# A change to a kernel

A Trainium2 kernel in raw Bass. Each change is traced through the code before it is run; then its result is given, and at the end why.

## The inputs

From the reference program:

~~~python
D_MODEL = 1024
BATCH = 1
SEQ = 256
DEPTH = 1
D_PLE = 256
D_ATTN = D_MODEL // 2
HEAD_DIM = 64
N_ATTN_HEADS = D_ATTN // HEAD_DIM
D_POOL = D_MODEL - D_ATTN
POOL_WINDOWS = (2, 4, 8, 16)
N_POOL_GROUPS = len(POOL_WINDOWS)
POOL_GROUP_DIM = D_POOL // N_POOL_GROUPS
D_MIX = D_ATTN + D_POOL
D_IN_PROJ = 3 * D_ATTN + D_POOL
MOBA_BLOCK = 256
MOBA_TOPK = 3
Q_CHUNK = 64
REL_BUCKETS = 32
REL_MAX_DIST = 128
N_EXPERT_GROUPS = 4
EXPERTS_PER_GROUP = 8
D_EXPERT = 512
TOP_K_INNER = 2
RMS_EPS = 1e-6
kernel_name = "hymba_moba_pool_hiermoe_block"
_drawn_inputs = setup_inputs
def setup_inputs(seed: int = 0) -> dict:
    key = jax.random.key(seed)
    ks = jax.random.split(key, 24)
    f32 = jnp.float32
    nrm = lambda k, shape, s: jax.random.normal(k, shape, f32) * s
    L, G, E = DEPTH, N_EXPERT_GROUPS, EXPERTS_PER_GROUP
    return {
        "x": nrm(ks[0], (BATCH, SEQ, D_MODEL), 1.0),
        "p": nrm(ks[1], (DEPTH, BATCH, SEQ, D_PLE), 1.0),
        "g_mix": 1.0 + nrm(ks[2], (L, D_MODEL), 0.05),
        "w_in": nrm(ks[3], (L, D_MODEL, D_IN_PROJ), D_MODEL ** -0.5),
        "w_pool": nrm(ks[4], (L, N_POOL_GROUPS, POOL_GROUP_DIM, POOL_GROUP_DIM), POOL_GROUP_DIM ** -0.5),
        "pool_scale": 1.0 + nrm(ks[5], (L, D_POOL), 0.1),
        "w_out": nrm(ks[6], (L, D_MIX, D_MODEL), D_MIX ** -0.5),
        "rel_bias": nrm(ks[7], (REL_BUCKETS, N_ATTN_HEADS), 0.5),
        "g_ffn": 1.0 + nrm(ks[8], (L, D_MODEL), 0.05),
        "w_r1": nrm(ks[9], (L, D_MODEL, G), D_MODEL ** -0.5),
        "b_r1": nrm(ks[10], (L, G), 0.01),
        "w_r2": nrm(ks[11], (L, G, D_MODEL, E), D_MODEL ** -0.5),
        "b_r2": nrm(ks[12], (L, G, E), 0.01),
        "w_gate": nrm(ks[13], (L, G, E, D_MODEL, D_EXPERT), D_MODEL ** -0.5),
        "w_up": nrm(ks[14], (L, G, E, D_MODEL, D_EXPERT), D_MODEL ** -0.5),
        "w_down": nrm(ks[15], (L, G, E, D_EXPERT, D_MODEL), D_EXPERT ** -0.5),
        "g_ple": 1.0 + nrm(ks[16], (L, D_MODEL), 0.05),
        "w_ple_proj": nrm(ks[17], (L, D_PLE, D_MODEL), D_PLE ** -0.5),
        "w_ple_gate": nrm(ks[18], (L, D_MODEL, D_MODEL), D_MODEL ** -0.5),
        "g_final": 1.0 + nrm(ks[19], (D_MODEL,), 0.05),
    }
def setup_inputs(seed=0):
    import zlib
    import numpy as np
    out = dict(_drawn_inputs(seed))
    spreads = {}
    factors = {'b_r1': 8.0, 'b_r2': 3.13, 'g_ple': 7.163}
    for name, (base, spread) in spreads.items():
        noise = np.random.default_rng([zlib.crc32(name.encode()), seed]).standard_normal(out[name].shape)
        drawn = base * np.exp(spread * noise) if base else spread * noise
        out[name] = __import__('jax').numpy.asarray(drawn.astype(out[name].dtype))
    for name, factor in factors.items():
        out[name] = (out[name] * factor).astype(out[name].dtype)
    return out
~~~

## The kernel

This version passes the check below. Parts that the changes do not touch are left out, as marked.

~~~python
from contextlib import ExitStack
import numpy as np
import concourse.bass as bass
from concourse import mybir
F32 = mybir.dt.float32
I32 = mybir.dt.int32
ALU = mybir.AluOpType
ACT = mybir.ActivationFunctionType
AX = mybir.AxisListType.X
P = 128
SEQ = 256
TILES = SEQ // P
D = 1024
HEADS, HEAD_DIM = 8, 64
D_ATTN = HEADS * HEAD_DIM
GROUPS, GROUP_EXPERTS, D_EXPERT = 4, 8, 512
EXPERTS = GROUPS * GROUP_EXPERTS
QUAD = 4
SLOTS = 32
QUADS_PER_STEP = 2
STEPS = EXPERTS // QUAD // QUADS_PER_STEP
PASSES = SEQ // SLOTS
D_PLE = 256
POOL_WINDOWS = (2, 4, 8, 16)
POOL_GROUPS = len(POOL_WINDOWS)
PAD = 16
BUCKETS, MAX_DIST = 32, 128
EPS = 1e-6
MASKED = -1e30
RING = 8
UNIT = 4096
W_IN_UNITS, W_OUT_UNITS, QUAD_UNITS = 4, 2, 12
EARLY = (4, 2, 6)
FIRST_EXPERT_UNIT = W_IN_UNITS + W_OUT_UNITS - len(EARLY)
STEP_UNITS = QUADS_PER_STEP * QUAD_UNITS
STEP_USES = STEP_UNITS // RING
EXPERT_UNITS = STEPS * STEP_UNITS
BIAS_ROW = 384
NO_SLOT = 1000.0
PIECES = ((0, 0, 512, 0), (0, 512, 1024, 1), (1, 0, 512, 2), (1, 512, 768, 3), (1, 768, 1024, 0))
PLE_BANKS = ((4, 5), (6, 4))
C_IDENT, C_FLIP, C_EARLIER, C_ONES, C_SLOT, C_FIRST, C_EDGE = 0, 128, 256, 384, 512, 544, 576
C_KEPT = C_EDGE + POOL_GROUPS * PAD
def layer_kernel(nc, a, out):
    with ExitStack() as ctx:
        def sbuf(name, cols, dt=F32, rows=P):
            return ctx.enter_context(nc.sbuf_tensor(name, [rows, cols], dt))
        def sem(name):
            return ctx.enter_context(nc.semaphore(name))
        ring = ctx.enter_context(nc.sbuf_tensor("ring", [P, RING, UNIT], F32))
        x_sb = ctx.enter_context(nc.sbuf_tensor("x_sb", [P, TILES, D], F32))
        h_sb = ctx.enter_context(nc.sbuf_tensor("h_sb", [P, TILES, D], F32))
        hT = ctx.enter_context(nc.sbuf_tensor("hT", [P, 8, SEQ], F32))
        qk_area = sbuf("qk_area", 2048)
        v_area = sbuf("v_area", 1024)
        bias_area = sbuf("bias_area", 2048)
        pool_area = sbuf("pool_area", 2816 + 512)
        attn_area = sbuf("attn_area", 2304)
        gains = ctx.enter_context(nc.sbuf_tensor("gains", [P, 3, 8], F32))
        g_final = sbuf("g_final_sb", D)
        consts = sbuf("consts", C_KEPT)
        w_pool = ctx.enter_context(nc.sbuf_tensor("w_pool_sb", [P, POOL_GROUPS, P], F32))
        pool_scale = sbuf("pool_scale_sb", POOL_GROUPS)
        router = ctx.enter_context(nc.sbuf_tensor("router", [P, 8, GROUPS + EXPERTS], F32))
        router_bias = sbuf("router_bias", GROUPS + EXPERTS)
        rel_bias = sbuf("rel_bias_sb", HEADS, rows=BUCKETS)
        eps = sbuf("eps", 1)
        warm = sbuf("warm", 16)
        sum_sq = sbuf("sum_sq", 16)
        base = sbuf("base", 8)
        root = sbuf("root", 8)
        rstd = sbuf("rstd", 8)
        row_max = ctx.enter_context(nc.sbuf_tensor("row_max", [P, HEADS, TILES], F32))
        neg_max = ctx.enter_context(nc.sbuf_tensor("neg_max", [P, HEADS, TILES], F32))
        row_sum = ctx.enter_context(nc.sbuf_tensor("row_sum", [P, TILES, HEADS], F32))
        row_inv = ctx.enter_context(nc.sbuf_tensor("row_inv", [P, TILES, HEADS], F32))
        routing = sbuf("routing", 12 * TILES * EXPERTS)
        tiny = ctx.enter_context(nc.sbuf_tensor("tiny", [P, 16, TILES], F32))
        ranks = ctx.enter_context(nc.sbuf_tensor("ranks", [P, TILES, EXPERTS], F32))
        most = tiny[:, 15, 0:1]
        most_int = sbuf("most_int", 1, I32)
        ident = consts[:, C_IDENT:C_IDENT + P]
        flip = consts[:, C_FLIP:C_FLIP + P]
        earlier = consts[:, C_EARLIER:C_EARLIER + P]
        ones = consts[:, C_ONES:C_ONES + P]
        slot_no = consts[:, C_SLOT:C_SLOT + SLOTS]
        first = consts[:, C_FIRST:C_FIRST + EXPERTS]
        edge = consts[:, C_EDGE:C_KEPT].rearrange("p (g t) -> p g t", g=POOL_GROUPS)
        small = routing[:, :].rearrange("p (i t e) -> p i t e", i=12, t=TILES)
        r1_sb = routing[:, 0:32].rearrange("p (i c g) -> p i c g", i=4, c=2)
# ... lines 91 to 106 left out
        hiddenT = bias_area[:, 1536:2048].rearrange("p (c s) -> p c s", c=4)
        width = POOL_GROUPS * (SEQ + PAD)
        u_pad, sum_a, sum_b = (pool_area[:, i * width:(i + 1) * width].rearrange("p (g t) -> p g t", g=POOL_GROUPS)
                               for i in range(3))
        select = pool_area[:, 0:256].rearrange("p (t e s) -> p t e s", t=TILES, e=QUAD)
# ... lines 112 to 119 left out
             [w_pool[:, :, :].rearrange("p g n -> p (g n)"), pool_area[:, 2816:3328]]]]
        scores = [attn_area[:, 384 * i:384 * i + 384] for i in range(2)]
        probs = [attn_area[:, 768 + 384 * i:768 + 384 * i + 384] for i in range(2)]
        probsT = [attn_area[:, 1536 + 384 * i:1536 + 384 * i + 384] for i in range(2)]
        silu = attn_area[:, 0:512]
        scratch = attn_area[:, 0:1024]
        pT = attn_area[:, 1536:2048].rearrange("p (c t) -> p c t", c=2)
        p_sb = h_sb[:, 0, 512:1024].rearrange("p (t n) -> p t n", t=TILES)
        gateT = bias_area[:, :].rearrange("p (c t) -> p c t", c=8)
        mixT = hT
        psum = ctx.enter_context(nc.psum_tensor("psum", [P, 8, 512], F32))
        bias_dram = nc.dram_tensor("bias_by_distance", [HEADS, BIAS_ROW], F32, kind="Internal").ap()
        x_in = [sem(f"x_in{t}") for t in range(TILES)]
        ident_in, consts_in, early_in, gains_in, later_gains_in = map(
            sem, ("ident_in", "consts_in", "early_in", "gains_in", "later_gains_in"))
        small_in, route_in = sem("small_in"), sem("route_in")
        bias_out, bias_in, tail_in, p_in, w_ple_in, out_done = map(
            sem, ("bias_out", "bias_in", "tail_in", "p_in", "w_ple_in", "out_done"))
        slot_in = [sem(f"slot_in{s}") for s in range(RING)]
        more_in = [sem(f"more_in{s}") for s in range(RING)]
        ring_free, more_free = sem("ring_free"), sem("more_free")
        vec = sem("vector_step")
        squared, squared_vec, based, rooted, inverted, normed = map(
            sem, ("squared", "squared_vec", "based", "rooted", "inverted", "normed"))
        scaled = [sem(f"scaled{t}") for t in range(TILES)]
        turned_ps, turned_act, turned_vec = map(sem, ("turned_ps", "turned_act", "turned_vec"))
        summed, filler_ready = sem("summed"), sem("filler_ready")
        bias_ps, bias_row_ready = map(sem, ("bias_ps", "bias_row_ready"))
        z_ps, z_act, z_vec = map(sem, ("z_ps", "z_act", "z_vec"))
        pooled, pool_step, pool_ps, pool_done, padded = map(
            sem, ("pooled", "pool_step", "pool_ps", "pool_done", "padded"))
        router_ready = sem("router_ready")
        scores_ps, scored, exped, probs_ps, probs_sb = map(
            sem, ("scores_ps", "scored", "exped", "probs_ps", "probs_sb"))
        attn_ps, attn_sb, attnT_ps, attnT_sb, mix_ps = map(
            sem, ("attn_ps", "attn_sb", "attnT_ps", "attnT_sb", "mix_ps"))
        logitsT_ps, logitsT_sb, logits_ps, exp_in, exp_out, chosen, rank_ps, routed = map(
            sem, ("logitsT_ps", "logitsT_sb", "logits_ps", "exp_in", "exp_out", "chosen", "rank_ps", "routed"))
        pT_ps, pT_sb, ple_ps, ple_sb = map(sem, ("pT_ps", "pT_sb", "ple_ps", "ple_sb"))
        open_ps, opened, final_x, gained, final_out, final_out_act = map(
            sem, ("gate_logits_ps", "gate_opened", "final_x", "gained", "final_out", "final_out_act"))
        names = ("selected", "sel_ready", "gath_ps", "xT_act", "xT_vec", "scat_ps", "scat_sb", "gate_ps", "silu_ready", "up_ps",
                 "hid_ready", "hidT_ps", "hidT_sb", "down_ps", "down_act", "down_vec", "scattered")
        early_in_0, early_in_1, early_in_2, early_in_3 = (sem(f"early_unit_in{i}") for i in range(4))
        x_added, copied_act = sem("x_added"), sem("copied_act")
        main_s = {n: sem("m_" + n) for n in names}
        more_s = {n: sem("o_" + n) for n in names}
        next_ranks = sem("next_ranks")
        w_in = a["w_in"][0].rearrange("(i p c) n -> i p (c n)", i=W_IN_UNITS, c=2)
        w_out = a["w_out"][0].rearrange("(i c p) n -> i p c n", i=W_OUT_UNITS, c=4)
        w_ple_gate = a["w_ple_gate"][0].rearrange("(j i p c) n -> j p i (c n)", j=2, i=2, c=2)
        w_ple = a["w_ple_proj"][0].rearrange("(c p) n -> p c n", p=P)
        w_gate, w_up = (a[n][0].rearrange("g (q e) (i p c) f -> (g q) i p e (c f)", e=QUAD, p=P, c=2)
                        for n in ("w_gate", "w_up"))
        w_down = a["w_down"][0].rearrange("g (q e) (i p) n -> (g q) i p e n", e=QUAD, p=P)
        x_dram = a["x"][0].rearrange("(t p) n -> t p n", p=P)
        out_dram = out[0].rearrange("(t p) n -> t p n", p=P)
        p_dram = a["p"][0, 0].rearrange("(t p) n -> p t n", p=P)
        def ring_position(u, first_quad):
            return FIRST_EXPERT_UNIT + u + (sum(early > u for early in EARLY) if first_quad else 0)
        def load_early(queue, which, experts, arrived):
            kind, part = divmod(EARLY[which], 4)
            for e in experts:
                places = early_place[which][e]
                n = 1024 // len(places)
                for i, place in enumerate(places):
                    queue.dma_start(place, (w_gate, w_up)[kind][0, part][:, e, n * i:n * i + n]).then_inc(arrived, 16)
        def broadcast(row):
            return row.rearrange("(o n) -> o n", o=1).broadcast_to([P, row.shape[0]])
        def unit(slot):
            return ring[:, slot, :]
        def expert_unit(slot):
            return unit(slot).rearrange("p (e n) -> p e n", e=QUAD)
        def squares(which, t):
            return 4 * which + 2 * t - (2 if which else 0)
        def sum_column(which, t, part):
            return 2 if part == 2 else 4 * which + 2 * t + part
        def half_of(v, t, half):
            return v[:, t, 512 * half:512 * half + 512]
        block = ctx.enter_context(nc.Block())
        @block.sync
        def _(sp):
            for t in range(TILES):
                sp.dma_start(x_sb[:, t, :], x_dram[t]).then_inc(x_in[t], 16)
            sp.dma_start(ident, a["consts"][:, 0:P]).then_inc(ident_in, 16)
            with nc.allow_non_contiguous_dma(reason="512 pairs of values"):
                sp.dma_start(gains[:, 0, :].rearrange("p (i c) -> p i c", c=2),
                             a["g_mix"][0].rearrange("(i p c) -> p i c", i=4, c=2)).then_inc(gains_in, 16)
            sp.sem_inc(ring_free, RING)
            def load_w_in(i):
                sp.dma_start(unit(i), w_in[i]).then_inc(slot_in[i], 16)
            load_w_in(0)
            sp.dma_start(consts[:, P:], a["consts"][:, P:C_KEPT]).then_inc(consts_in, 16)
            sp.dma_start(v_area[0:BUCKETS, 0:SEQ], a["consts"][0:BUCKETS, C_KEPT:]).then_inc(early_in, 16)
            sp.dma_start(rel_bias[:, :], a["rel_bias"]).then_inc(early_in, 16)
            for i in range(1, W_IN_UNITS):
                load_w_in(i)
            sp.dma_start(w_pool[:, :, :], a["w_pool"][0].rearrange("g c d -> c g d")).then_inc(small_in, 16)
            with nc.allow_non_contiguous_dma(reason="512 single values"):
                sp.dma_start(pool_scale[:, :], a["pool_scale"][0].rearrange("(g d) -> d g", d=P)).then_inc(small_in, 16)
                sp.dma_start(r1_sb, a["w_r1"][0].rearrange("(i p c) g -> p i c g", i=4, c=2)).then_inc(route_in, 16)
                for g in range(GROUPS):
                    sp.dma_start(r2_sb[:, g, :, :], a["w_r2"][0, g].rearrange("(i p c) e -> p i (c e)", i=4, c=2)
                                 ).then_inc(route_in, 16)
                sp.dma_start(router_bias[:, 0:GROUPS], broadcast(a["b_r1"][0])).then_inc(route_in, 16)
                sp.dma_start(router_bias[:, GROUPS:], broadcast(a["b_r2"][0].rearrange("g e -> (g e)"))
                             ).then_inc(route_in, 16)
                for which, name in ((1, "g_ffn"), (2, "g_ple")):
                    sp.dma_start(gains[:, which, :].rearrange("p (i c) -> p i c", c=2),
                                 a[name][0].rearrange("(i p c) -> p i c", i=4, c=2)).then_inc(later_gains_in, 16)
            sp.wait_ge(bias_in, 16)
            for i in range(W_OUT_UNITS):
                s = W_IN_UNITS + i
                sp.dma_start(unit(s).rearrange("p (c n) -> p c n", c=4), w_out[1 - i]).then_inc(slot_in[s], 16)
            def load_step(step, quad0, arrived, free, base, units=range(STEP_UNITS), first_quad=False):
                for u in units:
                    q, i = divmod(u, QUAD_UNITS)
                    kind, part = divmod(i, 4)
                    w = (w_gate, w_up, w_down)[kind]
                    position = ring_position(u, first_quad)
                    sp.wait_ge(free, step * STEP_UNITS + position - base + 1)
                    sp.dma_start(expert_unit(position % RING), w[bass.ds(quad0 + q, 1), part][0]
                                 ).then_inc(arrived[position % RING], 16)
            in_ring = [u for u in range(STEP_UNITS) if u not in EARLY]
            load_step(0, 0, slot_in, ring_free, 0, in_ring[:RING], True)
            sp.wait_ge(squared, squares(1, 1) + 2)
            load_early(sp, 1, (0,), early_in_1)
            sp.wait_ge(logitsT_ps, 1)
            load_early(sp, 1, (2,), early_in_1)
            sp.wait_ge(ple_ps, 2 * TILES)
            load_early(sp, 1, (1, 3), early_in_1)
            for t in range(TILES):
                sp.wait_ge(x_added, 2 * t + 2)
                load_early(sp, 2, (t,), early_in_3)
            load_step(0, 0, slot_in, ring_free, 0, in_ring[RING:], True)
            with sp.Fori(1, STEPS) as step:
                load_step(step, step * QUADS_PER_STEP, slot_in, ring_free, 0)
            sp.wait_ge(routed, 1)
            with sp.If(sp.value_load(most_int[0:1, 0:1], min_val=0, max_val=SEQ) > SLOTS):
# ... lines 259 to 264 left out
            for i in range(2):
                n = FIRST_EXPERT_UNIT + EXPERT_UNITS + i
                sp.wait_ge(ring_free, n + 1)
                sp.dma_start(unit(n % RING).rearrange("p (i n) -> p i n", i=2), w_ple_gate[i]
                             ).then_inc(slot_in[n % RING], 16)
            for t in range(TILES):
                for half in range(2):
# ... lines 272 to 276 left out
        def _(act):
            warmed = [0]
            def load_table(func):
                i = warmed[0]
                warmed[0] += 1
                act.activation(warm[:, i:i + 1], eps[:, 0:1], func)
            def square(which, t, part, source, ready, at):
                act.wait_ge(ready, at)
                n = squares(which, t) + part
                if n:
                    act.wait_ge(squared, n)
                column = sum_column(which, t, part)
                act.activation(scratch[:, 0:source.shape[1]], source, ACT.Square,
                               accum_out=sum_sq[:, column:column + 1]).then_inc(squared, 1)
# ... lines 291 to 303 left out
            def by_gain(which, dest, bank):
                for c in range(4):
                    last = act.activation(dest[:, c, :], psum[:, bank, P * c:P * c + P], ACT.Copy,
                                          scale=gains[:, which, c:c + 1])
                return last
            def turned_out(which, t, bank, dest):
                act.wait_ge(turned_ps, 4 * which + 2 * t + 1)
                by_gain(which, dest[:, 0:4, t * P:(t + 1) * P], bank).then_inc(turned_act, 1)
            act.wait_ge(vec, 1)
            load_table(ACT.Sqrt)
# ... lines 314 to 331 left out
            def exponents(h):
                act.wait_ge(scored, h + 1)
                if h >= 2:
                    act.wait_ge(probs_ps, h - 1)
                for t in range(TILES):
                    lo, hi = (0, 128) if t == 0 else (128, 384)
                    act.activation(probs[h % 2][:, lo:hi], scores[h % 2][:, lo:hi], ACT.Exp,
                                   bias=neg_max[:, h, t:t + 1], accum_out=row_sum[:, t, h:h + 1]).then_inc(exped, 1)
            def head_pair_out(pair):
                act.wait_ge(attnT_ps, pair + 1)
                act.copy(mixT[:, pair, :], psum[:, 7, 256:512]).then_inc(attnT_sb, 1)
            exponents(0)
            exponents(1)
            act.wait_ge(z_ps, 8)
            act.copy(v_sb[:, 1, :], psum[:, 7, :]).then_inc(z_act, 1)
            for h in range(HEADS):
# ... lines 348 to 352 left out
                act.copy(probsT[h % 2], psum[:, 6, 0:384]).then_inc(probs_sb, 1)
                if h % 2 == 0 and h >= 2:
                    head_pair_out(h // 2 - 1)
            load_table(ACT.Sqrt)
# ... lines 357 to 360 left out
            def ple_out(t, half):
                act.wait_ge(ple_ps, 2 * t + half + 1)
                act.copy(ple[t][:, 512 * half:512 * half + 512], psum[:, PLE_BANKS[t][half], :]).then_inc(ple_sb, 1)
            act.wait_ge(later_gains_in, 32)
            for t in range(TILES):
# ... lines 366 to 385 left out
            def moe_step(step, s):
                for q in range(QUADS_PER_STEP):
                    n = step * QUADS_PER_STEP + q
                    act.wait_ge(s["gath_ps"], n * 2 + 1)
                    by_gain(1, xT[:, 0:4, :], 6).then_inc(s["xT_act"], 1)
                    act.wait_ge(s["gate_ps"], n + 1)
                    act.activation(silu, psum[:, 4, :], ACT.Silu).then_inc(s["silu_ready"], 1)
                    act.wait_ge(s["hidT_ps"], n + 1)
                    act.copy(hiddenT[:, :, :], psum[:, 4, :].rearrange("p (c s) -> p c s", c=4)
                             ).then_inc(s["hidT_sb"], 1)
                    act.wait_ge(s["down_ps"], n + 1)
                    act.copy(down_sb[:, 0:512], psum[:, 6, :]).then_inc(s["down_act"], 1)
# ... lines 398 to 434 left out
        def _(pool):
            pool.memset(pool_area[:, 0:3 * width].rearrange("p (g t) -> p g t", g=3 * POOL_GROUPS)[:, :, 0:PAD], 0.0
                        ).then_inc(padded, 1)
            pool.wait_ge(bias_row_ready, 2)
            pool.dma_start(bias_dram[:, :], bias_row).then_inc(bias_out, 16)
            pool.wait_ge(bias_out, 16)
# ... lines 441 to 454 left out
            for stage, w in enumerate(POOL_WINDOWS):
# ... lines 456 to 466 left out
                source, dest = dest, (sum_b if dest is sum_a else sum_a)
            pool.wait_ge(pool_ps, POOL_GROUPS)
            load_early(pool, 0, (0, 1), early_in_0)
            pool.wait_ge(scored, HEADS)
# ... lines 471 to 476 left out
        def _(dve):
            steps = [0]
            def done(ins):
                steps[0] += 1
                ins.then_inc(vec, 1)
                dve.wait_ge(vec, steps[0])
            dve.memset(filler, 0.0).then_inc(filler_ready, 1)
            done(dve.memset(eps[:, :], EPS))
            dve.memset(bias_row[:, SEQ:BIAS_ROW], MASKED).then_inc(bias_row_ready, 1)
            def base_of(which, t):
                c = 2 * which + t
                dve.wait_ge(squared, squares(which, t) + 1)
                dve.tensor_scalar(base[:, c:c + 1], sum_sq[:, 2 * c:2 * c + 1], 1.0 / D, EPS, ALU.mult, ALU.add
                                  ).then_inc(based, 1)
            def invert(which, t):
                c = 2 * which + t
                dve.wait_ge(rooted, c + 1)
                dve.reciprocal(rstd[:, c:c + 1], root[:, c:c + 1]).then_inc(inverted, 1)
                dve.wait_ge(inverted, c + 1)
                return rstd[:, c:c + 1]
            def by_gain(which, dest, bank):
                return dve.tensor_tensor(dest, psum[:, bank, :].rearrange("p (c s) -> p c s", c=4),
                                         gains[:, which, 4:8].unsqueeze(2).broadcast_to([P, 4, P]), ALU.mult)
            def turned_out(which, t, bank, dest):
                dve.wait_ge(turned_ps, 4 * which + 2 * t + 2)
                by_gain(which, dest[:, 4:8, t * P:(t + 1) * P], bank).then_inc(turned_vec, 1)
            dve.wait_ge(x_in[1], 16)
            dve.tensor_tensor_reduce(h_sb[:, 1, :], x_sb[:, 1, :], x_sb[:, 1, :], 1.0, 0.0, ALU.mult, ALU.add,
# ... lines 505 to 513 left out
            dve.wait_ge(bias_ps, 1)
            dve.tensor_copy(bias_row[:, 0:SEQ], psum[0:HEADS, 7, 0:SEQ]).then_inc(bias_row_ready, 1)
            for b in range(2):
                dve.wait_ge(z_ps, 2 * b + 3)
# ... lines 518 to 523 left out
            def biased(h):
                dve.wait_ge(scores_ps, h + 1)
                if h >= 2:
                    dve.wait_ge(exped, 2 * (h - 1))
                for t in range(TILES):
                    lo, hi = (0, 128) if t == 0 else (128, 384)
                    done(dve.tensor_tensor_reduce(scores[h % 2][:, lo:hi], psum[:, 4 + h % 2, lo:hi],
                                                  bias_of[:, h, 256 - (hi - lo):256], 1.0, 3 * MASKED, ALU.add,
                                                  ALU.max, row_max[:, h, t:t + 1]))
                dve.tensor_scalar(neg_max[:, h, :], row_max[:, h, :], -1.0, None, ALU.mult).then_inc(scored, 1)
# ... lines 534 to 538 left out
            dve.wait_ge(small_in, 32)
            for g in range(POOL_GROUPS):
                dve.wait_ge(pool_ps, 2 * (g // 2) + 2)
                dve.tensor_scalar(mixT[:, 4 + g, :], psum[:, g // 2, 256 * (g % 2):256 * (g % 2) + 256],
# ... lines 543 to 570 left out
            def row(i):
                return small[:, i, :, :]
            def spread(v, n):
                return v.unsqueeze(2).broadcast_to([P, TILES, n])
# ... lines 575 to 584 left out
            group_logits, expert_logits = logits[:, :, 0:GROUPS], logits[:, :, GROUPS:GROUPS + EXPERTS]
            def one_hot(values, n, top, dest, scratch, inverse=False):
                done(dve.tensor_reduce(top, values, AX, ALU.max))
                done(dve.tensor_tensor(dest, values, spread(top, n), ALU.is_equal))
                done(dve.tensor_tensor(dest, dest, first[:, 0:n].unsqueeze(1).broadcast_to([P, TILES, n]), ALU.mult))
                done(dve.tensor_reduce(scratch, dest, AX, ALU.max))
                done(dve.tensor_tensor(dest, dest, spread(scratch, n), ALU.not_equal if inverse else ALU.is_equal))
# ... lines 592 to 627 left out
            done(dve.tensor_reduce(most, psum[:, 7, 64:96], AX, ALU.max))
            def moe_step(step, quad0, s, moved_on=None, first_quad=False):
                if moved_on is not None:
                    dve.wait_ge(next_ranks, moved_on)
                for q in range(QUADS_PER_STEP):
                    n = step * QUADS_PER_STEP + q
                    e0 = (quad0 + q) * QUAD
                    def of_quad(v):
                        return v[:, :, bass.ds(e0, QUAD)].unsqueeze(3).broadcast_to([P, TILES, QUAD, SLOTS])
# ... lines 637 to 639 left out
                    dve.wait_ge(s["selected"], n + 1)
                    if first_quad and q == 0:
                        work_out_gates()
                    dve.tensor_tensor(weighted, select, of_quad(gates), ALU.mult).then_inc(s["sel_ready"], 1)
# ... lines 644 to 675 left out
            for n, (t, lo, hi, _) in enumerate(PIECES):
# ... lines 677 to 680 left out
                if lo == 0:
                    base_of(3, t)
                    if t == 1:
                        dve.wait_ge(final_x, n + 1)
                        dve.tensor_tensor(gate, x_part, g_final[:, lo:hi], ALU.mult).then_inc(gained, 1)
                elif hi < D:
                    dve.wait_ge(squared, squares(3, 1) + 2)
                    dve.wait_ge(based, 7)
# ... lines 689 to 696 left out
                                                 op1=ALU.mult).then_inc(final_out, 1)
        @block.tensor
        def _(pe):
            def pairs(v, t, c):
                i, c2 = divmod(c, 2)
                return v[:, t, 256 * i + c2:256 * i + 256:2]
            def turn(which, t, source):
                for c in range(8):
                    if c % 4 == 0 and which == 1:
                        pe.wait_ge(summed, 2 * t + c // 4 + 1)
                    elif c % 4 == 0:
                        pe.wait_ge(*((summed, 4 + t + 1), (copied_act, t + 1))[c // 4])
                    last = pe.transpose(psum[:, 4 + 2 * t + c // 4, P * (c % 4):P * (c % 4) + P],
                                        pairs(source, t, c), ident)
                    if (which, t, c) == (1, 0, 0):
                        last.then_inc(ring_free, 1)
                    if c % 4 == 3:
                        last.then_inc(turned_ps, 1)
            def stay_warm(bank, n):
                for _ in range(n):
                    pe.matmul(psum[:, bank, 0:P], filler, filler, start=True, stop=True)
            pe.wait_ge(filler_ready, 1)
            stay_warm(7, 22)
            pe.wait_ge(ident_in, 16)
            for t in range(TILES):
                pe.wait_ge(scaled[t], 1)
                for c in range(8):
                    last = pe.transpose(psum[:, 2 * t + c // 4, P * (c % 4):P * (c % 4) + P], pairs(h_sb, t, c), ident)
                    if c % 4 == 3:
                        last.then_inc(turned_ps, 1)
            pe.wait_ge(early_in, 32)
            pe.matmul(psum[0:HEADS, 7, 0:SEQ], rel_bias[:, :], bucket_of, start=True, stop=True).then_inc(bias_ps, 1)
            chunk_bank = {**{c: c // 2 for c in range(8)}, **{12 + g: 4 + g // 2 for g in range(4)}}
            order = [12, 13, 14, 15, 0, 1, 4, 5, 2, 3, 6, 7]
            w = [unit(i).rearrange("p (c n) -> p c n", c=2) for i in range(W_IN_UNITS)]
            def project(c, m):
                half = SEQ * (m % 2)
                return pe.matmul(psum[:, chunk_bank[m], half:half + SEQ], w[c // 2][:, c % 2, P * m:P * m + P],
                                 hT[:, c, :], start=(c == 0 and m % 2 == 0), stop=(c == 7), skip_group_check=True)
            def project_v(c, t):
                return pe.matmul(psum[:, 6 + t, :], hT[:, c, t * P:(t + 1) * P], w[c // 2][:, c % 2, 1024:1536],
                                 start=(c == 0), stop=(c == 7), skip_group_check=True)
            pe.wait_ge(turned_act, 2)
            pe.wait_ge(turned_vec, 2)
            for c in range(6):
                if c % 2 == 0:
                    pe.wait_ge(slot_in[c // 2], 16)
                for m in order:
                    project(c, m)
            pe.wait_ge(slot_in[3], 16)
            for i in range(0, 12, 2):
                for m in order[i:i + 2]:
                    for c in (6, 7):
                        last = project(c, m)
                last.then_inc(z_ps, 1)
            def score(h):
                r = HEAD_DIM * (h % 2)
                q_h, k_h = (v[r:r + HEAD_DIM, h // 2, :] for v in (qT, kT))
                if h >= 2:
                    pe.wait_ge(scored, h - 1)
                pe.matmul(psum[:, 4 + h % 2, 0:128], q_h[:, 0:P], k_h[:, 0:P], start=True, stop=True)
                pe.matmul(psum[:, 4 + h % 2, 128:384], q_h[:, P:], k_h, start=True, stop=True).then_inc(scores_ps, 1)
            def mix(c, t, first_one, last_one):
                w_c = unit(W_IN_UNITS + 1 - c // 4).rearrange("p (c n) -> p c n", c=4)[:, c % 4, :]
                for half in range(2):
                    last = pe.matmul(psum[:, 2 * t + half, :], mixT[:, c, t * P:(t + 1) * P],
                                     w_c[:, 512 * half:512 * half + 512], start=first_one, stop=last_one,
                                     skip_group_check=True)
                    if last_one:
                        last.then_inc(mix_ps, 1)
            def turn_probs(h):
                pe.wait_ge(exped, 2 * (h + 1))
                if h >= 1:
                    pe.wait_ge(probs_sb, h)
                for i in range(3):
                    last = pe.transpose(psum[:, 6, P * i:P * i + P], probs[h % 2][:, P * i:P * i + P], ident)
                    if h + i == 0:
                        last.then_inc(ring_free, 1)
                last.then_inc(probs_ps, 1)
            def turn_pair(pair):
                pe.wait_ge(attn_sb, pair + 1)
                for t in range(TILES):
                    last = pe.transpose(psum[:, 7, 256 + P * t:256 + P * t + P],
                                        h_sb[:, t, pair * P:(pair + 1) * P], flip)
                last.then_inc(attnT_ps, 1)
            def attend(h):
                pe.wait_ge(probs_sb, h + 1)
                if h % 2 == 0 and h >= 2:
                    pe.wait_ge(attnT_sb, h // 2)
                o = psum[:, 7, 0:256].rearrange("p (t h d) -> p t h d", t=TILES, h=2)
                values = v_sb[:, :, h * HEAD_DIM:(h + 1) * HEAD_DIM]
                head_first = pe.matmul(o[:, 0, h % 2, :], probsT[h % 2][:, 0:P], values[:, 0, :], start=True, stop=True)
                if h == POOL_GROUPS - 1:
                    head_first.then_inc(ring_free, 1)
                pe.matmul(o[:, 1, h % 2, :], probsT[h % 2][:, P:2 * P], values[:, 0, :], start=True, stop=False)
                pe.matmul(o[:, 1, h % 2, :], probsT[h % 2][:, 2 * P:], values[:, 1, :], start=False, stop=True
                          ).then_inc(attn_ps, 1)
            pe.wait_ge(z_vec, 2)
            pe.wait_ge(z_act, 4)
            score(0)
            score(1)
            for c in range(8):
                for t in range(TILES):
                    last = project_v(c, t)
                    if t == 0 and c % 2 == 0 and c > 0:
                        last.then_inc(ring_free, 1)
                    if c == 7:
                        last.then_inc(z_ps, 1)
            pe.wait_ge(small_in, 32)
            for g in range(POOL_GROUPS):
                pe.wait_ge(pooled, g + 1)
                pe.matmul(psum[:, g // 2, 256 * (g % 2):256 * (g % 2) + 256], w_pool[:, g, :],
                          (sum_a, sum_b)[g % 2][:, g, PAD:], start=True, stop=True).then_inc(pool_ps, 1)
            pe.wait_ge(slot_in[4], 16)
            pe.wait_ge(consts_in, 16)
            pe.wait_ge(z_vec, 3)
            for h in range(HEADS):
                turn_probs(h)
                if h % 2 == 0 and h >= 2:
                    turn_pair(h // 2 - 1)
                if h + 2 < HEADS:
                    score(h + 2)
                if h == 0:
                    pe.wait_ge(z_act, 5)
                    pe.wait_ge(pool_done, POOL_GROUPS)
                if h < 4:
                    for t in range(TILES):
                        mix(4 + h, t, h == 0, False)
                elif h in (4, 5):
                    pe.wait_ge(slot_in[5], 16)
                    pe.wait_ge(attnT_sb, h - 3)
                    for t in range(TILES):
                        mix(h - 4, t, False, False)
                elif h == 7:
                    mix(2, 0, False, False)
                attend(h)
            mix(2, 1, False, False)
            pe.wait_ge(p_in, 16)
            pe.wait_ge(probs_sb, HEADS)
            for c in range(2):
                for t in range(TILES):
                    last = pe.transpose(psum[:, 6, SEQ * c + P * t:SEQ * c + P * t + P],
                                        p_sb[:, t, c * P:(c + 1) * P], ident)
            last.then_inc(pT_ps, 1)
            turn_pair(3)
            pe.wait_ge(attnT_sb, 4)
            for t in range(TILES):
                mix(3, t, False, True)
            for t in range(TILES):
                if t:
                    pe.wait_ge(pT_sb, 1)
                    pe.wait_ge(attnT_sb, 4)
                turn(1, t, h_sb)
            def embed(t, half, c):
                last = pe.matmul(psum[:, PLE_BANKS[t][half], :], pT[:, c, t * P:(t + 1) * P],
                                 w_ple_sb[:, c, 512 * half:512 * half + 512], start=(c == 0), stop=(c == 1))
                if c == 1:
                    last.then_inc(ple_ps, 1)
            pe.wait_ge(w_ple_in, 16)
            pe.wait_ge(turned_act, 3)
            embed(0, 0, 0)
            embed(0, 0, 1)
            pe.wait_ge(router_ready, 1 + GROUPS)
            pe.wait_ge(turned_act, 4)
            pe.wait_ge(turned_vec, 4)
            for c in range(8):
                last = pe.matmul(psum[0:GROUPS + EXPERTS, 6, 0:SEQ], router[:, c, :], hT[:, c, :],
                                 start=(c == 0), stop=(c == 7))
            last.then_inc(logitsT_ps, 1)
            embed(0, 1, 0)
            pe.wait_ge(logitsT_sb, 1)
            for t in range(TILES):
                last = pe.transpose(psum[:, 7, 64 * t:64 * t + GROUPS + EXPERTS], logitsT[:, t * P:(t + 1) * P],
                                    ident[0:GROUPS + EXPERTS, 0:GROUPS + EXPERTS])
            last.then_inc(logits_ps, 1)
            embed(0, 1, 1)
            embed(1, 0, 0)
            embed(1, 0, 1)
            pe.wait_ge(ple_sb, 1)
            embed(1, 1, 0)
            embed(1, 1, 1)
            def add_x(t, half):
                pe.matmul(psum[:, 2 * t + half, :], ident, half_of(x_sb, t, half), start=False, stop=False,
                          skip_group_check=True).then_inc(x_added, 1)
            add_x(0, 0)
            add_x(0, 1)
            pe.wait_ge(chosen, 1)
            taken = small[:, 6, :, :]
            pe.matmul(psum[:, 7, 0:32], earlier, taken[:, 0, :], start=True, stop=True)
            pe.matmul(psum[:, 7, 32:64], earlier, taken[:, 1, :], start=True, stop=False)
            pe.matmul(psum[:, 7, 32:64], ones, taken[:, 0, :], start=False, stop=True)
            pe.matmul(psum[:, 7, 64:96], ones, taken[:, 0, :], start=True, stop=False)
            pe.matmul(psum[:, 7, 64:96], ones, taken[:, 1, :], start=False, stop=True).then_inc(rank_ps, 1)
            add_x(1, 0)
            pe.wait_ge(ple_sb, 2 * TILES)
            def moe_step(step, s, arrived, free, base, first_quad=False):
                def unit_in(u):
                    if first_quad and u in EARLY:
                        which = EARLY.index(u)
                        for arrived_early, n_parts in (((early_in_0, 4),), ((early_in_1, 4),),
                                                       ((early_in_2, 3), (early_in_3, 2)))[which]:
                            pe.wait_ge(arrived_early, 16 * n_parts)
                        return [[v[:, lo:lo + 512] for v in places for lo in range(0, v.shape[1], 512)]
                                for places in early_place[which]]
# ... lines 901 to 905 left out
                def strips(bank, lhsT, w_u, part, start, stop, used_before):
                    for e in range(QUAD):
                        last = pe.matmul(psum[SLOTS * e:SLOTS * e + SLOTS, bank, :],
                                         lhsT[:, SLOTS * e:SLOTS * e + SLOTS], w_u[e][part],
                                         start=start, stop=stop, skip_group_check=True)
                        if used_before and e == 0:
                            last.then_inc(free, 1)
                    return last
                def gather(half, first_unit_used=False):
                    for c in range(4 * half, 4 * half + 4):
                        for t in range(TILES):
                            last = pe.matmul(psum[:, 6 + half, P * (c % 4):P * (c % 4) + P], pairs(h_sb, t, c),
                                             select[:, t, :, :], start=(t == 0), stop=(t == 1))
                            if first_unit_used and c % 4 + t == 0:
                                last.then_inc(free, 1)
                    return last
                for q in range(QUADS_PER_STEP):
                    n = step * QUADS_PER_STEP + q
                    pe.wait_ge(s["selected"], n + 1)
                    gather(0).then_inc(s["gath_ps"], 1)
                    if first_quad and q == 0:
                        add_x(1, 1)
                    pe.wait_ge(s["xT_act"], n + 1)
                    for kind, name in enumerate(("gate_ps", "up_ps")):
                        for i in range(4):
# ... lines 931 to 942 left out
                            w_u = unit_in(u)
                            gives_back = 4 * kind + i > 1 and not (first_quad and u - 1 in EARLY)
                            for c2 in range(2):
                                last = strips(4 + kind, xT[:, 2 * i + c2, :], w_u, c2, i + c2 == 0,
                                              i == 3 and c2 == 1, gives_back and c2 == 0)
                        last.then_inc(s[name], 1)
                    pe.wait_ge(s["hid_ready"], n + 1)
# ... lines 950 to 955 left out
                    for i in range(4):
# ... lines 957 to 959 left out
                        for half in range(2):
                            last = strips(6 + half, hiddenT[:, i, :], w_u, half, i == 0, i == 3,
                                          half == 0 and i > 0)
                    last.then_inc(s["down_ps"], 1)
                    pe.wait_ge(s["down_act"], n + 1)
                    pe.wait_ge(s["down_vec"], n + 1)
                    for t in range(TILES):
                        for half in range(2):
                            last = pe.matmul(psum[:, 2 * t + half, :], scatterT[:, t * P:(t + 1) * P],
                                             down_sb[:, 512 * half:512 * half + 512], start=False, stop=False,
                                             skip_group_check=True)
                            if t + half == 0:
                                last.then_inc(free, 1)
                        last.then_inc(s["scattered"], 1)
            pe.wait_ge(normed, 2)
            moe_step(0, main_s, slot_in, ring_free, 0, first_quad=True)
            with pe.Fori(1, STEPS) as step:
                moe_step(step, main_s, slot_in, ring_free, 0)
            pe.wait_ge(routed, 1)
            with pe.If(pe.value_load(most_int[0:1, 0:1], min_val=0, max_val=SEQ) > SLOTS):
# ... lines 980 to 987 left out
            for n in gate_positions:
                w_g.append(unit(n % RING).rearrange("p (c n) -> p c n", c=4))
            for n, (t, lo, hi, bank) in enumerate(PIECES):
                if n >= 4:
                    pe.wait_ge(opened, n - 3)
                pe.wait_ge(turned_act, 5 + t)
                pe.wait_ge(turned_vec, 5 + t)
                for c in range(8):
                    if n == 0 and c % 4 == 0:
                        at = gate_positions[c // 4]
                        pe.wait_ge(slot_in[at % RING], 16 * (at // RING + 1))
                    last = pe.matmul(psum[:, bank, 0:hi - lo],
                                     gateT[:, c, t * P:(t + 1) * P], w_g[c // 4][:, c % 4, lo:hi],
# ... lines 1001 to 1020 left out
INPUTS = ["x", "p", "g_mix", "w_in", "w_pool", "pool_scale", "w_out", "rel_bias", "g_ffn", "w_r1", "b_r1", "w_r2",
          "b_r2", "w_gate", "w_up", "w_down", "g_ple", "w_ple_proj", "w_ple_gate", "g_final"]
def kernel(**inputs):
    import concourse.bacc as bacc
    from concourse.bass_utils import run_bass_kernel_spmd
    nc = bacc.Bacc("TRN2", target_bir_lowering=False, num_devices=1)
    arrays, aps = {}, {}
    for name in [*INPUTS, "consts"]:
        array = constant_table() if name == "consts" else np.ascontiguousarray(inputs[name])
        arrays[f"in_{name}"] = array
        aps[name] = nc.dram_tensor(f"in_{name}", array.shape, mybir.dt.from_np(array.dtype), kind="ExternalInput").ap()
    out = nc.dram_tensor("out_x", (1, SEQ, D), F32, kind="ExternalOutput").ap()
# ... lines 1033 to 1036 left out
~~~

## The check

Each version is built for the chip and then run in the instruction-level simulator with its race detector on. The run must end, and the outputs must be finite and agree with the reference within bounds. A version can fail by a data race, a semaphore race, a deadlock, NaN or inf, wrong values, a read of memory that it has not written, or a refusal by the build. The simulator fills memory that was never written with NaN and refuses most reads of bytes that still belong to an earlier tile.

## Change 1, to the kernel above

~~~diff
--- before.py
+++ after.py
@@ -37,8 +37,10 @@
 EXPERT_UNITS = STEPS * STEP_UNITS
 BIAS_ROW = 384
 NO_SLOT = 1000.0
+MIX_BETWEEN = (((4, 0), (4, 1)), ((5, 0), (5, 1)), ((6, 0),), ((6, 1),), ((7, 0),), ((7, 1),),
+               ((0, 0), (0, 1)), ((1, 0), (1, 1)))
 PIECES = ((0, 0, 512, 0), (0, 512, 1024, 1), (1, 0, 512, 2), (1, 512, 768, 3), (1, 768, 1024, 0))
-PLE_BANKS = ((4, 5), (6, 4))
+PLE_BANKS = ((5, 4), (6, 5))
 C_IDENT, C_FLIP, C_EARLIER, C_ONES, C_SLOT, C_FIRST, C_EDGE = 0, 128, 256, 384, 512, 544, 576
 C_KEPT = C_EDGE + POOL_GROUPS * PAD
 def layer_kernel(nc, a, out):
@@ -161,6 +163,7 @@
         names = ("selected", "sel_ready", "gath_ps", "xT_act", "xT_vec", "scat_ps", "scat_sb", "gate_ps", "silu_ready", "up_ps",
                  "hid_ready", "hidT_ps", "hidT_sb", "down_ps", "down_act", "down_vec", "scattered")
         early_in_0, early_in_1, early_in_2, early_in_3 = (sem(f"early_unit_in{i}") for i in range(4))
+        w_in_first = sem("w_in_first_half")
         x_added, copied_act = sem("x_added"), sem("copied_act")
         main_s = {n: sem("m_" + n) for n in names}
         more_s = {n: sem("o_" + n) for n in names}
@@ -208,7 +211,8 @@
             sp.sem_inc(ring_free, RING)
             def load_w_in(i):
                 sp.dma_start(unit(i), w_in[i]).then_inc(slot_in[i], 16)
-            load_w_in(0)
+            sp.dma_start(unit(0)[:, 0:2048], w_in[0][:, 0:2048]).then_inc(w_in_first, 16)
+            sp.dma_start(unit(0)[:, 2048:], w_in[0][:, 2048:]).then_inc(slot_in[0], 16)
             sp.dma_start(consts[:, P:], a["consts"][:, P:C_KEPT]).then_inc(consts_in, 16)
             sp.dma_start(v_area[0:BUCKETS, 0:SEQ], a["consts"][0:BUCKETS, C_KEPT:]).then_inc(early_in, 16)
             sp.dma_start(rel_bias[:, :], a["rel_bias"]).then_inc(early_in, 16)
@@ -738,8 +742,9 @@
                                  start=(c == 0), stop=(c == 7), skip_group_check=True)
             pe.wait_ge(turned_act, 2)
             pe.wait_ge(turned_vec, 2)
+            pe.wait_ge(w_in_first, 16)
             for c in range(6):
-                if c % 2 == 0:
+                if c > 0 and c % 2 == 0 or c == 1:
                     pe.wait_ge(slot_in[c // 2], 16)
                 for m in order:
                     project(c, m)
@@ -786,16 +791,18 @@
                 o = psum[:, 7, 0:256].rearrange("p (t h d) -> p t h d", t=TILES, h=2)
                 values = v_sb[:, :, h * HEAD_DIM:(h + 1) * HEAD_DIM]
                 head_first = pe.matmul(o[:, 0, h % 2, :], probsT[h % 2][:, 0:P], values[:, 0, :], start=True, stop=True)
-                if h == POOL_GROUPS - 1:
+                if h == 5:
                     head_first.then_inc(ring_free, 1)
                 pe.matmul(o[:, 1, h % 2, :], probsT[h % 2][:, P:2 * P], values[:, 0, :], start=True, stop=False)
                 pe.matmul(o[:, 1, h % 2, :], probsT[h % 2][:, 2 * P:], values[:, 1, :], start=False, stop=True
                           ).then_inc(attn_ps, 1)
+            for t in range(TILES):
+                project_v(0, t)
             pe.wait_ge(z_vec, 2)
             pe.wait_ge(z_act, 4)
             score(0)
             score(1)
-            for c in range(8):
+            for c in range(1, 8):
                 for t in range(TILES):
                     last = project_v(c, t)
                     if t == 0 and c % 2 == 0 and c > 0:
@@ -819,17 +826,15 @@
                 if h == 0:
                     pe.wait_ge(z_act, 5)
                     pe.wait_ge(pool_done, POOL_GROUPS)
-                if h < 4:
-                    for t in range(TILES):
-                        mix(4 + h, t, h == 0, False)
-                elif h in (4, 5):
-                    pe.wait_ge(slot_in[5], 16)
-                    pe.wait_ge(attnT_sb, h - 3)
-                    for t in range(TILES):
-                        mix(h - 4, t, False, False)
-                elif h == 7:
-                    mix(2, 0, False, False)
+                for c, t in MIX_BETWEEN[h]:
+                    if c < 4:
+                        pe.wait_ge(slot_in[5], 16)
+                        pe.wait_ge(attnT_sb, c + 1)
+                    mix(c, t, (c, h) == (4, 0), False)
                 attend(h)
+            pe.wait_ge(attnT_sb, 3)
+            mix(2, 0, False, False)
+            turn_pair(3)
             mix(2, 1, False, False)
             pe.wait_ge(p_in, 16)
             pe.wait_ge(probs_sb, HEADS)
@@ -838,7 +843,6 @@
                     last = pe.transpose(psum[:, 6, SEQ * c + P * t:SEQ * c + P * t + P],
                                         p_sb[:, t, c * P:(c + 1) * P], ident)
             last.then_inc(pT_ps, 1)
-            turn_pair(3)
             pe.wait_ge(attnT_sb, 4)
             for t in range(TILES):
                 mix(3, t, False, True)
@@ -853,7 +857,7 @@
                 if c == 1:
                     last.then_inc(ple_ps, 1)
             pe.wait_ge(w_ple_in, 16)
-            pe.wait_ge(turned_act, 3)
+            pe.wait_ge(turned_vec, 3)
             embed(0, 0, 0)
             embed(0, 0, 1)
             pe.wait_ge(router_ready, 1 + GROUPS)
~~~

### Trace

1. The hunks, in order.
- Constants: `MIX_BETWEEN` gives each head its `mix` calls. `PLE_BANKS` goes from ((4,5),(6,4)) to ((5,4),(6,5)), PSUM banks 4 to 6.
- A new semaphore `w_in_first`.
- SP: the load of ring slot 0 becomes two DMAs, columns 0:2048 on `w_in_first` and 2048: on `slot_in[0]`.
- PE: `project` waits for `w_in_first` at c=0 and for `slot_in[0]` at c=1.
- PE: the `ring_free` increment in `attend` moves from h=3 to h=5.
- PE: `project_v(0, t)`, which writes banks 6 and 7, moves ahead of the `z_vec` and `z_act` waits. The loop then starts at c=1.
- PE: mixes are rescheduled, and `turn_pair(3)` moves ahead of the p transposes.
- PE: the wait before `embed(0, 0, 0)` is `turned_vec` 3 instead of `turned_act` 3.

2. Split load. Does each half carry the chunk that is read? `w[0]` is `unit(0)` viewed as c=2, n=2048, so c=0 is columns 0:2048 and c=1 is 2048:4096. `w_in[0]` has its free axis as (c n), 4096 columns, so the source halves match. The condition `c > 0 and c % 2 == 0 or c == 1` gives: c=1 waits for slot 0, c=2 for slot 1, c=4 for slot 2, c=3 and 5 for nothing new, and slot 3 is waited for before c=6,7. `slot_in[0]` still receives 16 in all from this load, so later counts stand. The Trainium skill's DMA page says only the full 16 means that the data landed. Each half has its own semaphore, so the two DMAs in flight cannot fill one count for each other. This closes.

3. Refill of slot 0. Can it overtake a read? It waits for `ring_free` 9, which is 8 initial plus the increment on `project_v(2, 0)`. That matmul follows every c=0 and c=1 read on PE. The moved `project_v(0, t)` is earlier still. Closed by `if t == 0 and c % 2 == 0 and c > 0`.

4. Release of slot 4 (`w_out[1]`, chunks 4 to 7). The last reader is now `mix(7, 1)`, which `MIX_BETWEEN[5]` holds. `attend(5)` follows it and its first matmul increments `ring_free`. The increments are three in `project_v`, one in `turn_probs(0)`, one here, then one in `turn(1, 0)`. Position 12 is slot 4 and needs 13 = 8+5; position 13 is slot 5 and needs 14, met after the last mix. SP only waits longer, and `slot_in[5]`, which PE needs at h=6, was issued before those waits. No cycle appears in the printed lines.

5. Moved `project_v(0, t)`. The write is `psum[:, 6 + t, :]`, so t=1 writes all of bank 7 over all partitions. Who used bank 7 before? PE ran `stay_warm(7, 22)` and the bias matmul into `psum[0:HEADS, 7, 0:SEQ]` with `.then_inc(bias_ps, 1)`. DVE then waits for `bias_ps` 1 and runs `dve.tensor_copy(bias_row[:, 0:SEQ], psum[0:HEADS, 7, 0:SEQ])`. That is a DVE read of bank 7, partitions 0:8. Must it finish before the new write?

6. In the old order PE first waited for `z_vec` 2. On DVE the projection copies, after waits `z_ps, 2 * b + 3`, follow the bias copy. DVE is strict FIFO, so `z_vec` at 2 implied that the bias copy had ended. The new calls stand above that wait, so it no longer protects them.

7. Is another path present? Between the bias matmul and the new write PE waits for:
- `turned_act` 2, from ACT's which=0 gain copies, which need the `turned_ps` increments issued before the bias matmul;
- `turned_vec` 2, from DVE's which=0 gain products;
- `w_in_first` and `slot_in[0..3]`, from SP loads that SP issues with no wait at all.

The DVE lines with `turned_out(0, ...)` are left out, but they lie above the bias copy. From the bias copy to the z copies the printed lines show only `for b in range(2)` and `dve.wait_ge(z_ps, 2 * b + 3)`, and that wait needs PE to be past `turned_vec` 2. So `turned_vec` 2 is reached before the copy in DVE's queue and says nothing about it. `bias_row_ready` is waited for by Pool, not PE, in the printed lines. PE takes no wait that comes after the copy. The 96 `project` matmuls between the two take time, yet they wait for nothing that DVE does after its bias copy.

8. Therefore the DVE read of bank 7, quadrant 0, and the PE write of `project_v(0, 1)` have no ordering. The Trainium skill's PSUM page says an engine pair on one bank and quadrant must be guarded by a semaphore, and that the chip does not arbitrate. A detector that follows semaphores finds the pair on any timing. Bank 6 at t=0 has no earlier reader in the printed lines: the first turns used banks 0 to 3.

9. Scores after the move. `score(0)` and `score(1)` write banks 4 and 5 and still follow `z_vec` 2 and `z_act` 4. Groups in banks 6 and 7 stay open across them, but in other banks, so no `first_mm` clears their bits. c=0 has start=True and c=7 stop=True, each once.

10. Mix schedule. h=0 runs (4,0) and (4,1) with start=True, for both halves, on banks 0 to 3. h=2 to 5 run (6,0),(6,1),(7,0),(7,1). h=6 runs chunk 0 with `attnT_sb` 1, h=7 chunk 1 with `attnT_sb` 2. After the loop `attnT_sb` 3 covers chunk 2, whose pair was turned at h=6 and is copied by ACT at h=6. Chunk 3 waits for 4. Every (c, t) appears once. `turn_pair(3)` waits for `attn_sb` 4 and writes bank 7 columns 256:512, after `attnT_sb` 3 freed them. It needs nothing from the p transposes in bank 6.

11. PLE banks. `embed(0, 0)` now writes bank 5, the half that DVE evacuates; `turned_vec` 3 (2 from the first norm plus t=0) covers it, if the left-out call passes that bank. `embed(0, 1)` writes bank 4 after `turned_act` 4. `embed(1, 0)` writes bank 6 after `logitsT_sb`. `embed(1, 1)` writes bank 5 after `ple_sb` 1, which is ACT's copy of `PLE_BANKS[0][0]` = 5. Consistent.

12. Weighing. Splitting, ring counts, mixes and PLE banks hold. The one fault is early and present on every schedule: the second hoisted `project_v` call overwrites bank 7 with nothing ordering it after DVE's bias copy. Values would probably stay right, since the copy has long time to finish, so the forecast is a data race report rather than wrong values. The remaining doubt is how the detector treats a pair that is far apart in time.

Verdict before the run: it fails with a data race (chance of passing: 12 in 100).

### Result

The version failed with a data race.

~~~text
PsumBankConflict: PSUM bank conflict (core 0): PE WRITE(psum) and the earlier DVE READ(psum) both use PSUM bank 7, partitions 0-31, and nothing orders them: the earlier instruction is DVE instruction #12 and engine PE is only synchronized with DVE instructions through #11.
Prior Instruction I-871 : DVE TensorCopy wait:S[bias_ps]>=1 out=[dt.float32@v_area_set+256:[[1024, 8], [1, 256]]] in=[dt.float32@psum_set+3584:[[4096, 8], [1, 256]]]  update:S[bias_row_ready]++1
Current Instruction I-1474 :  PE Matmult out=[dt.float32@psum_set+3584:[[4096, 128], [1, 512]]] in=[dt.float32@ring_set+1024:[[32768, 128], [1, 512]], dt.float32@hT_set+128:[[2048, 128], [1, 128]]] start_tensor_calc=True stop_tensor_calc=False tile_size=(128, 128) tile_position=(0, 0) 
~~~

## Trying a fix

Steps 5 to 8 found it. The earlier instruction, DVE #12, is the `bias_row` copy; the current one is `project_v(0, 1)` on bank 7. PE is synchronized only through #11. Waiting for `bias_row_ready` 2 supplies the copy's completion and keeps both calls hoisted.

~~~diff
--- before.py
+++ after.py
@@ -797,4 +797,5 @@
                 pe.matmul(o[:, 1, h % 2, :], probsT[h % 2][:, 2 * P:], values[:, 1, :], start=False, stop=True
                           ).then_inc(attn_ps, 1)
+            pe.wait_ge(bias_row_ready, 2)
             for t in range(TILES):
                 project_v(0, t)
~~~

The memset and the bias copy each add one to `bias_row_ready` on DVE, so count 2 includes the completed copy. The copy needs only `bias_ps` 1, which PE raised earlier, so no cycle is added. No printed line raises the count further. The remaining risk is a later fault hidden by this one, in left-out lines around the new PLE banks or moved transposes; steps 9 to 11 make that unlikely. Chance of passing: 88 in 100.

The patched version passed the check.

The run confirms that `pe.wait_ge(bias_row_ready, 2)` orders the bank 7 write after DVE's copy, and no second fault showed; the patched version was not run on a chip. It cures the fault and keeps the change. It also holds back `project_v(0, 0)`, which writes bank 6 and does not need the wait; inside the loop, for t=1 alone, it would by the code serve too, though that was not run. The PLE bank and mix hunks were not tested alone.

## Why change 1 failed

The rule comes from the message, and the Trainium skill's PSUM page agrees: two engines on one bank and quadrant need a semaphore between their accesses. In the passing kernel `pe.wait_ge(z_vec, 2)` stood above the bank 7 write and likely protected the bias copy, because DVE's z copies come after it; their lines are left out.

On a chip. No semaphore would hold PE back either. By the page, an overlap raises `PSUM_COLLISION` and mostly gives the reader wrong data. Yet 96 `project` matmuls lie between the bias matmul and the new write, so an overlap is unlikely. Not run on a chip, so harm is unclear.

The trace in hindsight. The forecast was right. Steps 5 to 7 decided it, and they hold.

The recount agrees: 8 times 12 gives 96 `project` matmuls, and slot 4 needs 13 = 8+5. Steps 6 and 7 inferred DVE's order across left-out lines; the message bears step 7 out, since PE's synchronization ends one DVE instruction short of the copy. Step 11 rested on the left-out `turned_out` calls for banks 4 and 5; the patched version keeps those banks and passes. The doubt in step 12 about a pair far apart in time is settled: the checker reports it. That the values would stay right was not run.

To carry over. When a matmul into a reused PSUM bank is hoisted above a wait, list every earlier read or write by another engine of that bank in the quadrants the matmul writes, and find a remaining wait that implies each has completed. Where none remains, add a wait that does, for example on the semaphore that the earlier instruction itself raises, even if PE never waited for it before.
